# A change to a kernel

A Trainium2 kernel in raw Bass. Each change is traced through the code before it is run; then its result is given, and at the end why.

## The inputs

From the reference program:

~~~python
D_MODEL = 1024
BATCH = 1
SEQ = 512
DEPTH = 2
NORM_EPS = 1e-6
ROPE_BASE = 10000.0
RW_HEADS = 4
RW_HEAD_DIM = 64
RW_DIM = RW_HEADS * RW_HEAD_DIM
RW_DECAY_RANK = 32
RW_A_RANK = 32
RW_V_RANK = 32
RW_GATE_RANK = 64
RW_GN_EPS = 64e-5
RW_IN = 3 * RW_DIM + RW_DECAY_RANK + RW_A_RANK + RW_GATE_RANK
RET_HEADS = 4
RET_HEAD_DIM = 64
RET_DIM = RET_HEADS * RET_HEAD_DIM
RET_CHUNK = 128
RET_IN = 4 * RET_DIM
MLA_HEADS = 8
MLA_NOPE = 64
MLA_ROPE = 32
MLA_V = 64
MLA_Q_RANK = 384
MLA_KV_RANK = 256
MLA_DIM = MLA_HEADS * MLA_V
MLA_IN = MLA_Q_RANK + MLA_KV_RANK + MLA_ROPE
ATTN_BLOCK = 128
IN_DIM = RW_IN + RET_IN + MLA_IN
MIX_DIM = RW_DIM + RET_DIM + MLA_DIM
D_FF = -(-(8 * D_MODEL) // (3 * 256)) * 256
N_EVEN = (DEPTH + 1) // 2
N_ODD = DEPTH // 2
RG_WIDTH = D_MODEL
RG_HEADS = 8
RG_HEAD_DIM = RG_WIDTH // RG_HEADS
RG_CONV = 4
RG_C = 8.0
RG_CONV_LEFT = 2
SC_WIDTH = D_MODEL
SC_CONV = 3
SC_CONV_LEFT = 1
EVEN_IN = 2 * RG_WIDTH + 4 * SC_WIDTH
GLA_HEADS = 4
def setup_inputs(seed=0):
    out = dict(first_inputs(seed))
    for name, value in second_inputs(seed + 1).items():
        if name != "x":
            out[name + "_2"] = value
    return out
def setup_inputs(seed=0):
    import zlib
    import numpy as np
    out = dict(_drawn_inputs(seed))
    spreads = {}
    factors = {'rw_gn_b': 3.125,
     'rw_v0': 28.192,
     'mla_q_norm': 3.71,
     'rg_gate_b_2': 8.0,
     'rw_v1': 6.404,
     'rw_v2': 6.641}
    for name, (base, spread) in spreads.items():
        noise = np.random.default_rng([zlib.crc32(name.encode()), seed]).standard_normal(out[name].shape)
        drawn = base * np.exp(spread * noise) if base else spread * noise
        out[name] = jnp.asarray(drawn.astype(out[name].dtype))
    for name, factor in factors.items():
        out[name] = (out[name] * factor).astype(out[name].dtype)
    return out
~~~

## The kernel

This version passes the check below. Parts that the changes do not touch are left out, as marked.

~~~python
from collections import deque
from contextlib import ExitStack
import numpy as np
import concourse.bass as bass
from concourse import mybir
ALU = mybir.AluOpType
ACT = mybir.ActivationFunctionType
F32 = mybir.dt.float32
F32R = mybir.dt.float32r
I32 = mybir.dt.int32
AX_X = mybir.AxisListType.X
P = 128
D = 1024
T = 512
NT = T // P
DT = D // P
# ... lines 17 to 23 left out
RW_CHUNK = 64
# ... lines 25 to 36 left out
GLA_CHUNK = 64
# ... lines 38 to 79 left out
def constants():
# ... lines 81 to 92 left out
    at, to = (i % RW_CHUNK)[:, None], np.arange(RW_CHUNK)[None, :]
# ... lines 94 to 125 left out
        for half in range(2):
# ... lines 127 to 134 left out
        for half in range(2):
# ... lines 136 to 150 left out
        for half in range(2):
# ... lines 152 to 155 left out
        for half in range(2):
# ... lines 157 to 179 left out
        for half in range(2):
# ... lines 181 to 213 left out
        for half in range(2):
# ... lines 215 to 262 left out
        self.sem, self.value = None, 0
    def up(self, sem):
        self.given[id(sem)] = self.given.get(id(sem), 0) + 1
        self.sem, self.value = sem, self.given[id(sem)]
        return sem
    def next(self, sem, n=1):
        self.seen[id(sem)] = self.seen.get(id(sem), 0) + n
        return self.seen[id(sem)]
def two_blocks(nc, x_in, pos_in, slabs_in, par_in, small_in, gates_in, con_in, gain_in, out):
    with ExitStack() as ctx:
# ... lines 273 to 301 left out
        epsilon = sb("epsilon", [P, 5])
# ... lines 303 to 307 left out
        def A(t, n=1):
            return arena[:, t:t + n, :]
        FIRST_HALF = slice(0, DT * P)
        SECOND_HALF = slice(DT * P, 2 * DT * P)
        def R(t):
            return arena_split[:, t, :]
        def flat(t, n):
            return arena[:, t:t + n, :].rearrange("p a b -> p (a b)")
        def cst(name):
            o, n = CON[name]
            return con[:, o:o + n]
        def pr(name, m=0):
            o, _ = PAR[name]
            return par[:, o + m:o + m + 1]
# ... lines 322 to 330 left out
        high_ready, parts_ready = sem("high_ready"), sem("parts_ready")
        slab_loaded = [sem(f"slab_loaded{i}") for i in range(SLOTS)]
        psum_ready, act_released, dve_released = sem("psum_ready"), sem("act_released"), sem("dve_released")
        act_done, dve_done, pool_done = sem("act_done"), sem("dve_done"), sem("pool_done")
        released = {"act": act_released, "dve": dve_released}
        square_ready = sem("square_ready")
        residual_square_ready = sem("residual_square_ready")
        odd_squares_summed = sem("odd_squares_summed")
        square_used = sem("square_used")
        squares_summed = sem("squares_summed")
# ... lines 341 to 348 left out
        residual_ready = sem("residual_ready")
# ... lines 350 to 403 left out
        slab_index = {name: n for n, (name, _) in enumerate(plan)}
        split_slabs = [name for name, _ in plan]
        split_index = {name: n for n, name in enumerate(split_slabs)}
        HN_HIGH, HN_LOW = 31, 39
        FN_HIGH, FN_LOW = list(range(37, 45)), [10, 11, 12, 30, 31, 32, 47, 48]
        LAT_HIGH, LAT_LOW = [47, 48, 49, 50, 51], [25, 26, 27, 28, 52]
        HN_HIGHS, HN_LOWS = list(range(HN_HIGH, HN_HIGH + DT)), list(range(HN_LOW, HN_LOW + DT))
        MIX_ORDER = (4, 5, 6, 7, 2, 3, 0, 1)
        MIX_HIGH = {4: 33, 5: 34, 6: 35, 7: 36, 2: 45, 3: 46, 0: 25, 1: 26}
        EVEN_ORDER = (8, 9, 10, 11, 12, 13, 14, 0, 1, 2, 3, 4, 5, 6, 7, 15)
# ... lines 414 to 416 left out
        slab_group, slab_freed = {}, {}
        book = {}
# ... lines 419 to 461 left out
            return A((46, 28)[hd % 2])[:, 0, :]
        def gla_mix(m):
            return m // 2 + 4 * (m % 2)
        def token_h(j, n):
            if j < 2:
                return trig[:, 2 * j + n, :]
            o = CON["decay"][0] + (2 * (j - 2) + n) * T
# ... lines 469 to 480 stand in the diff
        def q_tile(hd):
            return (hd + MLA_H // 2) % MLA_H
        def probabilities(u):
            return A(47 + u % P_TILES)[:, 0, 0:(u % NT + 1) * P]
        def turned(l, hd):
            side = (ring_high_plain, ring_low_plain)[hd % 2]
            slot = (split_index[f"q_nope{l}"] + hd // 2) % SLOTS
            return side[:, slot, :].rearrange("p (j t) -> p j t", t=T)
        def finished(key):
            return book[key][0] + 1
        def bank(key):
            return banks[bank_of[key]]
# ... lines 493 to 495 left out
        def taken(key):
            _, who, count = book[key]
            return released[who], count
        block = ctx.enter_context(nc.Block())
        @block.tensor
        def _(pe):
            cnt = Count()
            def open_bank(key):
                n = rotation.popleft()
                if n in last_user:
                    _, who, count = book[last_user[n]]
                    pe.wait_ge(released[who], count)
                bank_of[key] = n
                return banks[n]
            def enter(key, owner):
                owned[owner].append(key)
                book[key] = (len(order), owner, len(owned[owner]))
                order.append(key)
                last_user[bank_of[key]] = key
                rotation.append(bank_of[key])
            def group(key, owner):
                b = open_bank(key)
                enter(key, owner)
                return b
# ... lines 520 to 533 left out
            def split_slab(name):
                slab_group[slab_index[name]] = len(order)
                n = split_index[name]
                pe.wait_ge(slab_split, n + 1)
                return ring_high[:, n % SLOTS, :], ring_low[:, n % SLOTS, :]
            def product(out, weight, right, start, stop):
                pe.matmul(out, weight[0], right[0], start=start, stop=False)
                pe.matmul(out, weight[0], right[1], start=False, stop=False)
                return pe.matmul(out, weight[1], right[0], start=False, stop=stop)
# ... lines 543 to 551 left out
            def split_tiles(pair_of_views, first, kt):
                high, low = pair_of_views
                return [(high[:, first + k * P:first + (k + 1) * P], low[:, first + k * P:first + (k + 1) * P])
                        for k in range(kt)]
# ... lines 556 to 562 left out
            hn_parts = parts(HN_HIGHS, HN_LOWS)
# ... lines 564 to 568 left out
            def pair(name, keys, owners, step=None, between=None, rights=None):
                for n, (key, owner) in enumerate(zip(keys, owners)):
                    split_gemm(key, owner, split_tiles(split_slab(name), n * DT * P, DT), rights or hn_parts,
                               step if n == 0 else None)
                    if n == 0 and between:
                        between()
            def parts_step(k):
                pe.wait_ge(parts_ready, cnt.next(parts_ready))
            def token_major(keys, names, width, between=None):
                held = [open_bank(key) for key in keys]
# ... lines 579 to 593 left out
            def norm_sum(tag):
                pe.wait_ge(ones_loaded, 16)
                pe.wait_ge(squares_summed, cnt.next(squares_summed))
                gemm(("ss", tag), "act", rows, [cst("ones")], [A(51)[:, 0, :]])
# ... lines 598 to 718 left out
            def rwkv(l, beside):
# ... lines 720 to 751 left out
                def turned_inverse(n, hp):
                    bk = group(("X", l, n, hp), "act")
# ... lines 754 to 769 left out
                def by_token(name, left, right, hp):
                    bk = group((name, l, hp), "act")
# ... lines 772 to 873 left out
                for c in range(1, NC - 1):
                    if c in (3, 5):
                        beside(2)
                    bk = group(("st", l, c), "dve")
# ... lines 878 to 911 left out
            for l in range(DEPTH):
# ... lines 913 to 939 left out
                mix = dict(zip(MIX_ORDER, parts([MIX_HIGH[k] for k in MIX_ORDER], MIX_ORDER)))
                def out_weights(m):
                    return split_tiles(split_slab(f"out{l}_{m // 2}"), (m % 2) * DT * P, DT)
                held = {}
                early = [(k, m) for k in MIX_ORDER[:-2] for m in range(2)]
                def out_product(k, m):
                    if m not in held:
                        held[m] = open_bank(("o", l, m)), out_weights(m)
                    bk, w = held[m]
# ... lines 949 to 974 left out
                for half in range(2):
                    for j in range(half * FH, (half + 1) * FH):
                        if j == 0:
                            both = split_slab(f"gu{l}_0")
                            split_gemm(("up", l, 0), "dve", split_tiles(both, DT * P, DT), fn_parts, parts_step)
                            norm_sum(("ffn", l))
                            split_gemm(("gate", l, 0), "act", split_tiles(both, 0, DT), fn_parts)
                            slab_group[slab_index[f"gu{l}_0"]] = len(order) - 1
                        else:
                            pair(f"gu{l}_{j}", [("gate", l, j), ("up", l, j)], ["act", "dve"], rights=fn_parts)
                    for m in range(DT):
                        split_gemm(("down", l, m, half), "dve", split_tiles(split_slab(f"down{l}_{m}_{half}"), 0, FH),
                                   parts(FF_HIGH, FF_LOW), parts_step if m == 0 else None)
            def norm_sum_both():
                pe.wait_ge(squares_summed, cnt.next(squares_summed))
                gemm(("ss", "even"), "act", rows, [cst("ones")], [A(10)[:, 0, :]])
                gemm(("ss", "final"), "act", rows, [cst("ones")], [A(51)[:, 0, :]])
# ... lines 992 to 1000 left out
            pair("even_xa_za0", [("xa", 0), ("za", 0)], ["dve", "act"], parts_step, norm_sum_both)
            for m in range(DT):
                if m:
                    rg_gates(m)
                pair(f"even_xb_gc{m}", [("xb", m), ("gc", m)], ["dve", "dve"])
                if m == 0:
                    rg_gates(0)
                if m < DT - 1:
# ... lines 1009 to 1042 stand in the diff
                pe.wait_ge(*taken(("gv", 0, NT - 1)))
                b = group("lr", "dve")
                for j in range(NT):
                    js = slice(j * P, (j + 1) * P)
                    mm = pe.transpose(b[:, js], A(GATE_TOKEN)[:, 0, js], cst("ident"))
                mm.then_inc(psum_ready, 1)
            def gla_gates(hd):
                pe.wait_ge(*taken("lr"))
                ways = [group(("gz", hd, d), "dve") for d in range(2)]
                o = GLR + hd * P
                for j in range(NT):
                    js = slice(j * P, (j + 1) * P)
                    for d, b in enumerate(ways):
                        r = slice(GATE_ROWS * d, GATE_ROWS * d + 1 + GATE_RANK)
                        mm = pe.matmul(b[:, js], A(24)[r, 0, js], small[r, o:o + P], start=(j == 0), stop=(j == NT - 1))
                mm.then_inc(psum_ready, 2)
            def gla_sums(hd):
                for d in range(2):
                    pe.wait_ge(*taken(("gz", hd, d)))
                ways = [group(("gc", hd, half), "act") for half in range(2)]
                for d in range(2):
                    for j in range(NT):
                        for half, b in enumerate(ways):
                            r = slice(GLA_CHUNK * half, GLA_CHUNK * (half + 1))
                            o = (d * NT + j) * GLA_CHUNK
                            mm = pe.matmul(b[:, o:o + GLA_CHUNK], gla_t(hd, d, 0)[r, j * P:(j + 1) * P],
                                           cst(("sum_forward", "sum_backward")[d])[r], start=(d == 0 and j == 0),
                                           stop=(d == 1 and j == NT - 1))
                mm.then_inc(psum_ready, 2)
            def values_of(n, between=None):
# ... lines 1073 to 1088 left out
                    mm = pe.matmul(b[:, :], cst("ones"), gla_square_tile(hd, eh), start=(eh == 0), stop=(eh == 1))
                mm.then_inc(psum_ready, 1)
            def gla_scores(hd):
                long, short = (group(("gs", hd, n), "dve") for n in range(2))
                early, late = slice(0, GLA_CHUNK), slice(GLA_CHUNK, P)
                for j in range(NT):
                    js = slice(j * P, (j + 1) * P)
                    ss = slice(j * GLA_CHUNK, (j + 1) * GLA_CHUNK)
# ... lines 1097 to 1173 left out
            mix = parts([16 + k for k in range(DT)], [gla_mix(k) for k in range(DT)])
            def token_mix(k, j):
                return [m[:, j * P:(j + 1) * P] for m in mix[k]]
            for n in range(2):
                w = []
                held = [group(("oo", j, n), "dve") for j in range(NT)]
# ... lines 1180 to 1203 left out
        def _(act):
            cnt = Count()
            f = act.activation
            def copy_out(key, dst, rows=slice(0, P), n=T, scale=1.0, func=ACT.Copy):
                act.wait_ge(psum_ready, finished(key))
                b = bank(key)
                f(dst, b[rows, 0:n], func, scale=scale).then_inc(cnt.up(act_released), 1)
            def inverse_root(key, to, n, eps=0):
                act.wait_ge(psum_ready, finished(key))
                b = bank(key)
                f(to, b[:, :], ACT.Ln, bias=epsilon[:, eps:eps + 1], scale=1.0 / n).then_inc(cnt.up(act_done), 1)
                act.wait_ge(cnt.sem, cnt.value)
                f(to, to, ACT.Exp, scale=-0.5).then_inc(cnt.up(act_released), 1)
# ... lines 1217 to 1225 left out
            def prepare(name, slabs=SLOTS):
                for n in range(len(splits), min(split_index[name] + slabs, len(split_slabs))):
                    slab, cols = plan[slab_index[split_slabs[n]]]
                    at = slab_index[slab]
                    act.wait_ge(slab_loaded[at % SLOTS], 16 * (at // SLOTS + 1))
                    if n >= SLOTS:
                        old = split_slabs[n - SLOTS]
                        act.wait_ge(*slab_freed.get(old, (psum_ready, slab_group[slab_index[old]] + 1)))
                    f(ring_high[:, n % SLOTS, 0:cols], ring[:, at % SLOTS, 0:cols],
                      ACT.Copy).then_inc(cnt.up(slab_high_ready), 1)
                    splits.append(slab)
# ... lines 1237 to 1248 left out
            for l in range(DEPTH):
# ... lines 1250 to 1261 left out
                if l == 0:
                    prepare(f"in{l}_k")
                    for n in range(2):
# ... lines 1265 to 1267 left out
                        f(trig[:, 2 * n + 1, :], trig[:, 2 * n, :], ACT.Sin,
                          scale=con[:, o + n:o + n + 1]).then_inc(cnt.up(act_done), 1)
# ... lines 1270 to 1290 left out
                for j in range(NT):
                    act.wait_ge(psum_ready, finished(("rv", l, j)))
                    b = bank(("rv", l, j))
                    f(A(KEY_TOKEN)[:, 0, j * P + 64:j * P + 96], b[:, RW_DIM:RV_WIDTH], ACT.Copy,
                      scale=rstd_token[:, j:j + 1]).then_inc(cnt.up(act_done), 1)
                    f(A(21 + j // 2)[:, 0, j % 2 * RW_DIM:(j % 2 + 1) * RW_DIM], b[:, 0:RW_DIM], ACT.Copy,
                      scale=rstd_token[:, j:j + 1]).then_inc(cnt.up(act_released), 1)
# ... lines 1298 to 1337 left out
                for u in range(MLA_H * NT + 4):
# ... lines 1339 to 1354 left out
                    if u < MLA_H * NT:
# ... lines 1356 to 1359 left out
                        f(probabilities(u), bank(("s", l, u))[:, 0:(u % NT + 1) * P], ACT.Exp, bias=stat[:, 1, u:u + 1],
                          scale=-1.0, accum_out=stat[:, 2, u:u + 1]).then_inc(cnt.up(act_released), 1)
# ... lines 1362 to 1446 left out
                act.wait_ge(square_used, cnt.next(square_used))
# ... lines 1448 to 1452 left out
                for half in range(2):
                    for j in range(half * FH, (half + 1) * FH):
                        prepare(f"gu{l}_{j}")
                        if l == 0 and j == 2:
                            act.wait_ge(lam_exp_ready, cnt.next(lam_exp_ready))
                            f(sp_t[:, 0, :], sp_t[:, 0, :], ACT.Exp, scale=-1.0).then_inc(cnt.up(lam_ready), 1)
# ... lines 1459 to 1468 left out
                for m in range(DT):
                    prepare(f"down{l}_{m}_1")
                    act.wait_ge(*taken(("down", l, m, 1)))
                    if l == DEPTH - 1:
                        if m >= 2:
                            act.wait_ge(gained_used, cnt.next(gained_used))
                        f(A(8 + m % 2)[:, 0, :], h[:, m, :], ACT.Square, scale=pr("final_norm", m)).then_inc(cnt.up(act_done), 1)
# ... lines 1476 to 1478 left out
                act.wait_ge(square_used, cnt.next(square_used))
# ... lines 1480 to 1483 left out
            def recurrence(m):
                for d in range(2):
                    for g in range(2):
# ... lines 1487 to 1490 left out
                        f(A(26 + 2 * d + g)[:, 0, :], b[:, :], ACT.Sigmoid,
                                     bias=pr("gate_b", (d * 2 + g) * DT + m)).then_inc(cnt.up(act_released), 1)
# ... lines 1493 to 1495 left out
                for d in range(2):
                    r = A(26 + 2 * d)[:, 0, :]
                    f(A(48 + d)[:, 0, :], r, ACT.Tanh, scale=splus[:, d * DT + m:d * DT + m + 1]).then_inc(cnt.up(act_done), 1)
                    f(rg_a(d), r, ACT.Exp, scale=sp_t[:, 1, d * DT + m:d * DT + m + 1]).then_inc(cnt.up(act_done), 1)
                act.wait_ge(cnt.sem, cnt.value)
                for d in range(2):
                    f(A(26 + 2 * d)[:, 0, :], rg_a(d), ACT.Square).then_inc(cnt.up(conv_padded), 1)
# ... lines 1503 to 1525 left out
            for k in EVEN_ORDER[0:7]:
                mix_high(k)
            act.wait_ge(psum_ready, finished(("zb", DT - 1)))
            act.wait_ge(mix_even_ready, cnt.next(mix_even_ready, 2))
            for k in EVEN_ORDER[7:11]:
                mix_high(k)
            scaled_silu(("zb", DT - 1), A(25)[:, 0, :])
            for k in EVEN_ORDER[11:15]:
                mix_high(k)
            prepare("even_out0")
# ... lines 1536 to 1558 stand in the diff
            def gla_logs(hd):
                for d in range(2):
                    act.wait_ge(psum_ready, finished(("gz", hd, d)))
                    z = gla_t(hd, d, 1)
                    f(z, bank(("gz", hd, d))[:, :], ACT.Abs).then_inc(cnt.up(act_done), 1)
                    act.wait_ge(cnt.sem, cnt.value)
                    f(z, z, ACT.Exp, scale=-1.0).then_inc(cnt.up(act_done), 1)
                    act.wait_ge(cnt.sem, cnt.value)
                    f(z, z, ACT.Ln, bias=1.0).then_inc(cnt.up(gla_log_ready), 1)
            def gla_exps(hd):
                for half in range(2):
                    act.wait_ge(psum_ready, finished(("gc", hd, half)))
                    for d in range(2):
                        cum = bank(("gc", hd, half))[:, d * 256:(d + 1) * 256].rearrange("p (j t) -> p j t", t=GLA_CHUNK)
                        end = GLA_CHUNK - 1 if d == 0 else 0
                        f(halves(gla_t(hd, d, 1))[:, :, half, :], cum, ACT.Exp, scale=1 / 16.0).then_inc(cnt.up(act_done), 1)
                        f(halves(gla_t(hd, d, 2))[:, :, half, :], cum, ACT.Exp, scale=-1 / 16.0).then_inc(cnt.up(act_done), 1)
                        filled = cnt.value
                        f(gla_dec[:, hd % 3, d, :].rearrange("p (j s) -> p j s", s=2)[:, :, half], cum[:, :, end],
                          ACT.Exp, scale=1 / 16.0).then_inc(cnt.up(act_released if d else act_done), 1)
                act.wait_ge(act_done, filled)
                for d in range(2):
                    middle = GLA_CHUNK - 1 if d == 0 else GLA_CHUNK
                    f(gla_pair(hd, d)[:, :, middle::P], cst("ones")[:, 0:2 * NT].rearrange("p (a j) -> p a j", a=2),
                      ACT.Copy).then_inc(cnt.up(gla_exps_ready), 1)
            def gla_values(n):
                skip = 2 * GATE_RANK if n == 0 else 0
                o = n * GV_WIDTH - 2 * GATE_RANK + skip
                for j in range(NT):
                    act.wait_ge(psum_ready, finished(("gv", n, j)))
                    b = bank(("gv", n, j))
                    if n == 0:
                        for d in range(2):
                            at = j * P + GATE_ROWS * d + 1
                            f(A(GATE_TOKEN)[:, 0, at:at + GATE_RANK], b[:, d * GATE_RANK:(d + 1) * GATE_RANK], ACT.Copy,
                              scale=rstd_token[:, j:j + 1]).then_inc(cnt.up(act_done), 1)
                    f(gv(j)[:, o:o + GV_WIDTH - skip], b[:, skip:GV_WIDTH], ACT.Copy,
                      scale=rstd_token[:, j:j + 1]).then_inc(cnt.up(act_released), 1)
# ... lines 1597 to 1620 left out
            def gla_out(hd):
                if hd >= 2:
                    act.wait_ge(gla_o_used, cnt.next(gla_o_used))
                for eh in range(2):
                    act.wait_ge(psum_ready, finished(("go", hd, eh)))
                    b = bank(("go", hd, eh))
                    f(gla_out_tile(hd, eh), b[:, :], ACT.Copy).then_inc(cnt.up(act_done), 1)
                    f(gla_square_tile(hd, eh), b[:, :], ACT.Square).then_inc(cnt.up(act_released), 1)
# ... lines 1629 to 1663 left out
            for n in range(2):
                for j in range(NT):
# ... lines 1666 to 1669 left out
                    if n == 0:
                        f(out_rstd[:, 0, j:j + 1], out_squares[:, j, 0:1], ACT.Identity, bias=epsilon[:, 0:1],
                          scale=1.0 / D).then_inc(cnt.up(act_done), 1)
                        if j == NT - 1:
                            prepare("odd_out1_0")
                    else:
                        f(out_rstd[:, 1, j:j + 1], out_squares[:, j, 1:2], ACT.Ln, bias=out_rstd[:, 0, j:j + 1],
                          scale=1.0 / D).then_inc(cnt.up(act_done), 1)
# ... lines 1678 to 1680 left out
        def _(dve):
            cnt = Count()
            tt, stt, ts, cp = dve.tensor_tensor, dve.scalar_tensor_tensor, dve.tensor_scalar, dve.tensor_copy
            MUL, ADD, SUB, MAX, MIN = ALU.mult, ALU.add, ALU.subtract, ALU.max, ALU.min
            def sum_squares(before=None):
                acc = A(51)[:, 0, :]
                for m in range(DT):
                    if before:
                        before(m)
                    dve.wait_ge(square_ready, cnt.next(square_ready))
                    sq = A(49 + m % 2)[:, 0, :]
                    sig = squares_summed if m == DT - 1 else square_used
                    if m:
                        dve.wait_ge(cnt.sem, cnt.value)
                        tt(acc, acc, sq, ADD).then_inc(cnt.up(sig), 1)
                    else:
                        cp(acc, sq).then_inc(cnt.up(sig), 1)
# ... lines 1698 to 1711 left out
            def prepare(name, slabs=SLOTS):
                for n in range(len(splits), min(split_index[name] + slabs, len(split_slabs))):
                    slab, cols = plan[slab_index[split_slabs[n]]]
                    at = slab_index[slab] % SLOTS
                    dve.wait_ge(slab_high_ready, cnt.next(slab_high_ready))
                    tt(ring_low[:, n % SLOTS, 0:cols], ring[:, at, 0:cols], ring_high[:, n % SLOTS, 0:cols].bitcast(F32),
                       SUB).then_inc(cnt.up(slab_split), 1)
                    splits.append(slab)
# ... lines 1720 to 1722 left out
            def gained_low(m, gain, dst, high):
                dve.wait_ge(high_ready, cnt.next(high_ready))
                stt(R(dst), h[:, m, :], gain, R(high).bitcast(F32), MUL, SUB).then_inc(cnt.up(parts_ready), 1)
# ... lines 1726 to 1739 left out
            def residual(key, slab_of, gain, highs, lows, gained=False):
                acc = A(51)[:, 0, :]
# ... lines 1742 to 1763 left out
            def recurrence_rates():
# ... lines 1765 to 1778 left out
                sq = stat[:, 0, 0:2 * DT]
# ... lines 1780 to 1795 left out
            for l in range(DEPTH):
# ... lines 1797 to 1927 left out
                between = {2 * NT: lambda: decay_scan(0), 4 * NT: lambda: decay_scan(1), 6 * NT: decay_before}
# ... lines 1929 to 2140 left out
            for m in range(DT):
                stt(h[:, m, :], h[:, m, :], pr("final_norm", m), A(28)[:, 0, :], MUL, MUL).then_inc(cnt.up(dve_done), 1)
# ... lines 2143 to 2148 left out
            def gated_inputs(m):
# ... lines 2150 to 2154 left out
                for d in range(2):
                    dve.wait_ge(conv_padded, cnt.next(conv_padded))
                    t = A(48 + d)[:, 0, :]
                    stt(t, A(26 + 2 * d)[:, 0, :], 1.0, t, ADD, MUL).then_inc(cnt.up(sqrt_ready), 1)
            def gated(m):
                for d in range(2):
# ... lines 2161 to 2165 left out
                    dve.tensor_tensor_scan(A(50 + d)[:, 0, step], rg_a(d)[:, step], i[:, step], 0.0,
                                                  MUL, ADD).then_inc(cnt.up(gated_ready if d else dve_done), 1)
                dve.wait_ge(gated_ready, m + 1)
                dve.wait_ge(cnt.sem, cnt.value)
                tt(A(50)[:, 0, :], A(50)[:, 0, :], A(51)[:, 0, :], ADD).then_inc(cnt.up(dve_done), 1)
                dve.wait_ge(cnt.sem, cnt.value)
                tt(A(m)[:, 0, :], A(50)[:, 0, :], A(21 + m % 2)[:, 0, :], MUL).then_inc(cnt.up(mix_even_ready), 1)
            def convolved(m):
# ... lines 2174 to 2177 left out
                ts(ua, xa[:, 0:T], pr("conv_w", m), pr("conv_b", m), MUL, ADD).then_inc(cnt.up(dve_done), 1)
                for k in range(1, 4):
                    dve.wait_ge(cnt.sem, cnt.value)
                    stt(ua, xa[:, k:k + T], pr("conv_w", k * DT + m), ua, MUL, ADD).then_inc(cnt.up(conv_ready if k == 3 else dve_done), 1)
# ... lines 2182 to 2184 left out
            def short_conv(m):
# ... lines 2186 to 2191 left out
                ts(c, xg[:, 0:T], pr("sc_w", m), None, MUL).then_inc(cnt.up(dve_done), 1)
                for k in range(1, 3):
                    dve.wait_ge(cnt.sem, cnt.value)
                    stt(c, xg[:, k:k + T], pr("sc_w", k * DT + m), c, MUL, ADD).then_inc(cnt.up(dve_done), 1)
# ... lines 2196 to 2199 left out
            for m in range(DT):
# ... lines 2201 to 2219 left out
                if last:
                    for k in EVEN_ORDER[0:7]:
# ... lines 2222 to 2225 left out
                if last:
                    for k in EVEN_ORDER[7:11]:
                        mix_low(k)
                dve.wait_ge(cnt.sem, cnt.value)
                dve.wait_ge(*taken(("zb", m)))
                tt(yb, yb, A(25)[:, 0, :], MUL).then_inc(cnt.up(silu_used), 1)
            for k in EVEN_ORDER[11:15]:
# ... lines 2233 to 2255 stand in the diff
            for m in range(8):
                dve.wait_ge(psum_ready, finished(("qk", m)))
                stt(A(m)[:, 0, :], bank(("qk", m))[:, :], P ** -0.5 if m < 4 else 1.0, rstd[:, :], MUL,
                    MUL).then_inc(cnt.up(dve_released), 1)
                prepare(f"odd_qk{m // 2}")
            dve.memset(A(GATE_TOKEN)[:, 0, :], 1.0).then_inc(cnt.up(gate_ones_ready), 1)
            norm_columns("odd")
            def gla_log_gates(hd):
                for d in range(2):
                    dve.wait_ge(gla_log_ready, cnt.next(gla_log_ready))
                    stt(gla_t(hd, d, 0), bank(("gz", hd, d))[:, :], 0.0, gla_t(hd, d, 1), MIN, SUB).then_inc(cnt.up(dve_released), 1)
            def gla_decayed(hd):
                for d in range(2):
                    dve.wait_ge(gla_exps_ready, cnt.next(gla_exps_ready))
                    kst, q, k = (gla_t(hd, d, i) for i in range(3))
                    dve.wait_ge(*taken(("qk", 7)))
# ... lines 2272 to 2285 left out
            def gla_masked(hd):
# ... lines 2287 to 2296 left out
                tt(within, bank(("gs", hd, 1))[:, 0:256].rearrange("p (j t) -> p j t", t=GLA_CHUNK),
                   cst("gla_short")[:, None, :].broadcast_to((P, NT, GLA_CHUNK)), MUL).then_inc(cnt.up(dve_released), 1)
                dve.wait_ge(cnt.sem, cnt.value)
                for half in range(2):
                    r = slice(GLA_CHUNK * half, GLA_CHUNK * (half + 1))
                    own = halves(pt)[r, :, half, :]
                    tt(own, own, within[r], ADD).then_inc(cnt.up(gla_pt_ready if half else dve_done), 1)
            def gla_states(hd):
                dve.wait_ge(psum_ready, finished(("gkv", hd, 0)))
                both = (flat(35, 3) if hd % 2 else ring_low_plain[:, OUT_SLOT, :])[:, 0:512]
                cp(both, bank(("gkv", hd, 0))[:, :]).then_inc(cnt.up(dve_released), 1)
                for step in range(1, NT - 1):
# ... lines 2309 to 2311 left out
                    for d in range(2):
                        j = step if d == 0 else NT - 1 - step
                        stt(gla_state(hd, d, step + 1), gla_state(hd, d, step), gla_through[:, hd % 3, d, j:j + 1],
                            b[:, d * 256:(d + 1) * 256], MUL, ADD).then_inc(cnt.up(dve_released if d else dve_done), 1)
            def gla_gated(hd):
                dve.wait_ge(*taken(("gss", hd)))
                for eh in range(2):
                    o = gla_out_tile(hd, eh)
                    stt(o, o, pr("gla_norm", eh), gla_root_tile(hd), MUL, MUL).then_inc(cnt.up(dve_done), 1)
# ... lines 2321 to 2324 left out
                if hd < 2:
                    dve.wait_ge(cnt.sem, cnt.value)
                    cp(stat[:, 0, 0:1], stat[:, 1, 0:1]).then_inc(cnt.up(gla_o_used), 1)
# ... lines 2328 to 2334 left out
            cp(A(24)[0:2 * GATE_ROWS, 0, :], bank("lr")[0:2 * GATE_ROWS, :]).then_inc(cnt.up(dve_released), 1)
# ... lines 2336 to 2376 left out
            for n in range(2):
                for j in range(NT):
# ... lines 2379 to 2383 left out
                    else:
                        dve.wait_ge(cnt.sem, cnt.value)
                        dve.wait_ge(out_rstd_ready, cnt.next(out_rstd_ready))
                        for half in range(2):
                            y = out_tile(j, half)
                            stt(y, y, out_rstd[:, 2, j:j + 1], token_h(j, half), MUL, ADD).then_inc(cnt.up(output_ready), 1)
        @block.gpsimd
        def _(pool):
            cnt = Count()
            total, sq = A(51)[:, 0, :], A(50)[:, 0, :]
            pool.wait_ge(slab_split, 1)
            for m in range(DT):
                pool.wait_ge(x_loaded[m // 2], 16)
                if m:
                    pool.wait_ge(cnt.sem, cnt.value)
                    pool.tensor_tensor(sq, h[:, m, :], h[:, m, :], ALU.mult).then_inc(cnt.up(pool_done), 1)
                    pool.wait_ge(cnt.sem, cnt.value)
                    pool.tensor_tensor(total, total, sq, ALU.add).then_inc(
                        cnt.up(squares_summed if m == DT - 1 else pool_done), 1)
                else:
                    pool.tensor_tensor(total, h[:, m, :], h[:, m, :], ALU.mult).then_inc(cnt.up(pool_done), 1)
            pool.wait_ge(con_loaded, 16)
            for l in range(DEPTH):
                for to, m in ((0, 1), (0, 2), (QT, QT + 1)):
# ... lines 2408 to 2410 left out
                    pool.tensor_tensor(A(to)[:, 0, :], A(to)[:, 0, :], A(m)[:, 0, :], ALU.add).then_inc(
# ... lines 2412 to 2420 left out
                if l:
                    pool.tensor_tensor(first, first, v, ALU.subtract).then_inc(cnt.up(pool_done), 1)
                    pool.wait_ge(*taken(("vgate", l, 1)))
                    pool.wait_ge(cnt.sem, cnt.value)
                    pool.tensor_tensor(first, first, gate, ALU.mult).then_inc(cnt.up(pool_done), 1)
                    pool.wait_ge(cnt.sem, cnt.value)
                    pool.tensor_tensor(v, v, first, ALU.add).then_inc(cnt.up(values_ready), 1)
# ... lines 2428 to 2435 left out
                pool.wait_ge(r_decayed, cnt.next(r_decayed))
                pool.wait_ge(k_decayed, l + 1)
                pool.wait_ge(inverse_ready, 2 * (l + 1))
                pool.tensor_tensor(chunked(27), chunked(12), end, ALU.mult).then_inc(cnt.up(k_carried), 1)
                pool.wait_ge(psum_ready, finished(("MV", l, 1)))
                for n in range(2):
                    diagonal = A(51 + n)[:, 0, :].rearrange("p (j a d) -> p j a d", a=2, d=RW_HD)
                    eye = cst("ident_heads")[:, None, None, :].broadcast_to((P, NT, 2, RW_HD))
# ... lines 2444 to 2457 stand in the diff
            sp.dma_start(h[:, 0:2, :], x_in[:, 0:2, :]).then_inc(x_loaded[0], 16)
            sp.dma_start(par[:, :], par_in).then_inc(par_loaded, 16)
            at = 0
            def turn(to, source, size, count, tiles, signal):
                for n in range(count):
                    o = n ^ 1
                    base = 64 if tiles == 1 else 0
                    sp.dma_start(A(to, tiles)[base + n * size:base + (n + 1) * size],
                                 A(source, tiles)[base + o * size:base + (o + 1) * size]).then_inc(signal, 16)
            layer_of = {f(l): (f, l) for l in range(DEPTH) for f in (krope_slot, ret_slot, qrope_slot)}
            for n, (name, cols) in enumerate(plan):
                where, l = layer_of.get(name, (None, None))
                if where is krope_slot:
                    sp.wait_ge(krope_scaled, l + 1)
                    turn(5, 30, 16, 2, 1, krope_turned)
                if where is ret_slot:
# ... lines 2474 to 2476 left out
                if where is qrope_slot:
# ... lines 2478 to 2532 left out
~~~

## The check

Each version is built for the chip and then run in the instruction-level simulator with its race detector on. The run must end, and the outputs must be finite and agree with the reference within bounds. A version can fail by a data race, a semaphore race, a deadlock, NaN or inf, wrong values, a read of memory that it has not written, or a refusal by the build. The simulator fills memory that was never written with NaN and refuses most reads of bytes that still belong to an earlier tile.

## Change 1, to the kernel above

~~~diff
--- before.py
+++ after.py
@@ -469,12 +469,14 @@
             return con[:, o:o + T]
         OUT_GAIN, OUT_TILE = 51, 8
         KEY_TOKEN, GATE_TOKEN = 6, 47
+        SUM_AFTER = 7
         def krope_slot(l):
             return f"q_nope{l}"
         def ret_slot(l):
             return f"kv_up{l}"
         def qrope_slot(l):
             return f"out{l}_1"
+        TOKENS = (slice(0, T // 2), slice(T // 2, T))
         T_OWNER = ("dve", "act", "act", "act")
         P_TILES = 6
         VALUE_UNITS = {0: (0,), 2: (1,), 4: (2, 3)}
@@ -1009,34 +1011,63 @@
                     pair(f"even_xa_za{m + 1}", [("xa", m + 1), ("za", m + 1)], ["dve", "act"])
                 pair(f"even_gb_zb{m}", [("gb", m), ("zb", m)], ["dve", "act"])
             mix = dict(zip(EVEN_ORDER, parts([EVEN_HIGH[k] for k in EVEN_ORDER], EVEN_ORDER)))
-            for m in range(DT):
+            for m in range(DT - 1):
                 w = split_tiles(split_slab(f"even_out{m}"), 0, 2 * DT)
                 split_gemm(("eo", m), "act", [w[k] for k in EVEN_ORDER], [mix[k] for k in EVEN_ORDER],
                            parts_step if m == 0 else None)
-            norm_sum("even_post")
+            def half_norm_sum(half):
+                ts = TOKENS[half]
+                pe.wait_ge(squares_summed, cnt.next(squares_summed))
+                b = group(("ss", "even_post", half), "act")
+                pe.matmul(b[:, ts], cst("ones"), A(51)[:, 0, ts], start=True, stop=True).then_inc(psum_ready, 1)
+            w = split_tiles(split_slab(f"even_out{DT - 1}"), 0, 2 * DT)
+            for half, ts in enumerate(TOKENS):
+                b = group(("eo", DT - 1, half), "act")
+                for n, k in enumerate(EVEN_ORDER):
+                    mm = product(b[:, ts], w[k], tuple(x[:, ts] for x in mix[k]), n == 0, n == 2 * DT - 1)
+                    if half and n == SUM_AFTER:
+                        half_norm_sum(0)
+                mm.then_inc(psum_ready, 1)
+            slab_group[slab_index[f"even_out{DT - 1}"]] = book["eo", DT - 1, 1][0]
             held = []
             for n in range(4):
-                w = split_tiles(split_slab(f"odd_qk{n // 2}"), n % 2 * DT * P, DT)
+                w = split_tiles(split_slab("odd_qk0"), n % 2 * DT * P, DT) if n < 2 else None
                 held.append((group(("qk", n), "dve"), w))
-            def odd_product(n, k):
+            def odd_product(n, half, k):
                 bk, w = held[n]
-                mm = product(bk[:, :], w[k], hn_parts[k], k == 0, k == DT - 1)
-                if k == DT - 1:
+                if w is None:
+                    w = split_tiles(split_slab("odd_qk1"), n % 2 * DT * P, DT)
+                    held[n] = bk, w
+                ts = TOKENS[half]
+                mm = product(bk[:, ts], w[k], tuple(x[:, ts] for x in hn_parts[k]), half == 0 and k == 0,
+                             half == 1 and k == DT - 1)
+                if half and k == DT - 1:
                     mm.then_inc(psum_ready, 1)
-            later = [(n, k) for k in range(DT) for n in (2, 3)]
             for k in range(DT):
                 parts_step(k)
                 for n in range(2):
-                    odd_product(n, k)
-                odd_product(*later.pop(0))
-            for n, k in later:
-                odd_product(n, k)
+                    odd_product(n, 0, k)
+                if k == 2:
+                    half_norm_sum(1)
+            later = [(n, half, k) for half in range(2) for k in range(DT) for n in (2, 3)]
+            for n, half, k in later[:2 * DT]:
+                odd_product(n, half, k)
+            del later[:2 * DT]
+            for k in range(DT):
+                parts_step(k)
+                for n in range(2):
+                    odd_product(n, 1, k)
+                if k < 4:
+                    odd_product(*later.pop(0))
+            for n, half, k in later:
+                odd_product(n, half, k)
             for n in range(2):
                 slab_group[slab_index[f"odd_qk{n}"]] = book["qk", 2 * n + 1][0]
             def odd_norm_sum():
-                pe.wait_ge(odd_squares_summed, 1)
+                pe.wait_ge(odd_squares_summed, 2)
                 gemm(("ss", "odd"), "act", rows, [cst("ones")], [A(8)[:, 0, :]])
-            pair("odd_qk2", [("qk", 4), ("qk", 5)], ["dve"] * 2, None, odd_norm_sum)
+            pair("odd_qk2", [("qk", 4), ("qk", 5)], ["dve"] * 2)
+            odd_norm_sum()
             pair("odd_qk3", [("qk", 6), ("qk", 7)], ["dve"] * 2)
             norm_columns("odd")
             def gate_rows():
@@ -1536,23 +1567,46 @@
             act.wait_ge(silu_used, cnt.next(silu_used))
             mix_high(EVEN_ORDER[15])
             act.preload_act_table_set(ROOTS)
-            def outputs(name, tag, slab_of, base):
-                for m in range(DT):
-                    prepare(slab_of(m))
-                    copy_out((name, m), A(base + m)[:, 0, :])
-                    if m >= 2:
-                        act.wait_ge(square_used, cnt.next(square_used))
-                    act.wait_ge(cnt.sem, cnt.value)
-                    f(A(49 + m % 2)[:, 0, :], A(base + m)[:, 0, :], ACT.Square).then_inc(cnt.up(square_ready), 1)
-                act.wait_ge(square_used, cnt.next(square_used))
-                if name == "eo":
+            for m in range(DT - 1):
+                prepare(f"even_out{m}")
+                copy_out(("eo", m), A(16 + m)[:, 0, :])
+                if m >= 2:
+                    act.wait_ge(square_used, cnt.next(square_used))
+                act.wait_ge(cnt.sem, cnt.value)
+                f(A(49 + m % 2)[:, 0, :], A(16 + m)[:, 0, :], ACT.Square).then_inc(cnt.up(square_ready), 1)
+            prepare(f"even_out{DT - 1}")
+            act.wait_ge(square_used, cnt.next(square_used))
+            def last_output(half):
+                ts = TOKENS[half]
+                act.wait_ge(psum_ready, finished(("eo", DT - 1, half)))
+                b = bank(("eo", DT - 1, half))
+                f(A(49 + (DT - 1) % 2)[:, 0, ts], b[:, ts], ACT.Square).then_inc(cnt.up(square_ready), 1)
+                f(A(16 + DT - 1)[:, 0, ts], b[:, ts], ACT.Copy).then_inc(cnt.up(act_released), 1)
+            def half_root(half):
+                ts = TOKENS[half]
+                act.wait_ge(psum_ready, finished(("ss", "even_post", half)))
+                to = A(52)[:, 0, ts]
+                f(to, bank(("ss", "even_post", half))[:, ts], ACT.Ln, bias=epsilon[:, 0:1], scale=1.0 / D).then_inc(
+                    cnt.up(act_done), 1)
+                act.wait_ge(cnt.sem, cnt.value)
+                f(to, to, ACT.Exp, scale=-0.5).then_inc(cnt.up(act_released), 1)
+            def odd_high(m, half):
+                ts = TOKENS[half]
+                act.wait_ge(residual_ready, cnt.next(residual_ready))
+                f(R(HN_HIGHS[m])[:, ts], h[:, m, ts], ACT.Copy, scale=pr("odd_pre", m)).then_inc(cnt.up(high_ready), 1)
+                f(A(m)[:, 0, ts], h[:, m, ts], ACT.Square).then_inc(cnt.up(residual_square_ready), 1)
+            last_output(0)
+            half_root(0)
+            for m in range(DT):
+                odd_high(m, 0)
+                if m == 1:
+                    last_output(1)
+                if m == 2:
                     prepare("odd_qk0")
-                inverse_root(("ss", tag), A(52)[:, 0, :], D)
-            outputs("eo", "even_post", lambda m: f"even_out{m}", 16)
+                if m == 4:
+                    half_root(1)
             for m in range(DT):
-                act.wait_ge(residual_ready, cnt.next(residual_ready))
-                f(R(HN_HIGHS[m]), h[:, m, :], ACT.Copy, scale=pr("odd_pre", m)).then_inc(cnt.up(high_ready), 1)
-                f(A(m)[:, 0, :], h[:, m, :], ACT.Square).then_inc(cnt.up(residual_square_ready), 1)
+                odd_high(m, 1)
             prepare("odd_qk2")
             inverse_root(("ss", "odd"), rstd[:, :], D)
             prepare("odd_qk3")
@@ -2233,23 +2287,47 @@
                 mix_low(k)
             prepare("even_out0")
             mix_low(EVEN_ORDER[15])
-            def post_norm(tag, gain, signal, slab_of, base, pre=None):
-                sum_squares(lambda m: prepare(slab_of(m)))
-                if pre:
-                    prepare("odd_qk0")
-                dve.wait_ge(*taken(("ss", tag)))
+            acc = A(51)[:, 0, :]
+            for m in range(DT - 1):
+                prepare(f"even_out{m}")
+                dve.wait_ge(square_ready, cnt.next(square_ready))
+                sq = A(49 + m % 2)[:, 0, :]
+                if m:
+                    dve.wait_ge(cnt.sem, cnt.value)
+                    tt(acc, acc, sq, ADD).then_inc(cnt.up(square_used), 1)
+                else:
+                    cp(acc, sq).then_inc(cnt.up(square_used), 1)
+            prepare(f"even_out{DT - 1}")
+            others_summed = cnt.value
+            def last_square(half):
+                ts = TOKENS[half]
+                dve.wait_ge(square_ready, cnt.next(square_ready))
+                dve.wait_ge(square_used, others_summed)
+                tt(acc[:, ts], acc[:, ts], A(49 + (DT - 1) % 2)[:, 0, ts], ADD).then_inc(cnt.up(squares_summed), 1)
+            def odd_input(half, between):
+                ts = TOKENS[half]
+                dve.wait_ge(*taken(("ss", "even_post", half)))
                 gained = []
                 for m in range(DT + 2):
                     if m < DT:
-                        y = A(base + m)[:, 0, :]
-                        stt(y, y, pr(gain, m), A(52)[:, 0, :], MUL, MUL).then_inc(cnt.up(dve_done), 1)
+                        y = A(16 + m)[:, 0, ts]
+                        if m == DT - 1:
+                            dve.wait_ge(*taken(("eo", m, half)))
+                        stt(y, y, pr("even_post", m), A(52)[:, 0, ts], MUL, MUL).then_inc(cnt.up(dve_done), 1)
                         gained.append(cnt.value)
                     if 1 <= m <= DT:
                         dve.wait_ge(dve_done, gained[m - 1])
-                        tt(h[:, m - 1, :], h[:, m - 1, :], A(base + m - 1)[:, 0, :], ADD).then_inc(cnt.up(signal), 1)
-                    if pre and m >= 2:
-                        gained_low(m - 2, pr(pre, m - 2), HN_LOWS[m - 2], HN_HIGHS[m - 2])
-            post_norm("even_post", "even_post", residual_ready, lambda m: f"even_out{m}", 16, "odd_pre")
+                        tt(h[:, m - 1, ts], h[:, m - 1, ts], A(16 + m - 1)[:, 0, ts], ADD).then_inc(cnt.up(residual_ready), 1)
+                    if m >= 2:
+                        k = m - 2
+                        dve.wait_ge(high_ready, cnt.next(high_ready))
+                        stt(R(HN_LOWS[k])[:, ts], h[:, k, ts], pr("odd_pre", k), R(HN_HIGHS[k])[:, ts].bitcast(F32), MUL,
+                            SUB).then_inc(cnt.up(parts_ready), 1)
+                    if m in between:
+                        between[m]()
+            last_square(0)
+            odd_input(0, {3: lambda: last_square(1), 4: lambda: prepare("odd_qk0")})
+            odd_input(1, {})
             prepare("odd_qk2")
             dve.wait_ge(*taken(("ss", "odd")))
             cp(stat[:, 0, 0:1], stat[:, 1, 0:1]).then_inc(cnt.up(rstd_token_ready), 1)
@@ -2444,14 +2522,13 @@
                     ends = decay_end[:, :, n::2].rearrange("p a j -> p j a")[:, :, :, None].broadcast_to((P, NT, 2, RW_HD))
                     pool.tensor_tensor(diagonal, eye, ends, ALU.mult).then_inc(cnt.up(end_diagonal_ready if n else pool_done), 1)
             total = A(8)[:, 0, :]
-            pool.wait_ge(residual_square_ready, DT)
-            for m in range(DT):
-                if m:
-                    pool.wait_ge(cnt.sem, cnt.value)
-                    pool.tensor_tensor(total, total, A(m)[:, 0, :], ALU.add).then_inc(
-                        cnt.up(odd_squares_summed if m == DT - 1 else pool_done), 1)
-                else:
-                    pool.tensor_copy(total, A(m)[:, 0, :]).then_inc(cnt.up(pool_done), 1)
+            pool.wait_ge(residual_square_ready, 2 * DT)
+            for half, ts in enumerate(TOKENS):
+                for m in range(1, DT):
+                    if m > 1:
+                        pool.wait_ge(cnt.sem, cnt.value)
+                    pool.tensor_tensor(total[:, ts], total[:, ts] if m > 1 else A(0)[:, 0, ts], A(m)[:, 0, ts],
+                                       ALU.add).then_inc(cnt.up(odd_squares_summed if m == DT - 1 else pool_done), 1)
         @block.sync
         def _(sp):
             cnt = Count()
~~~

### Trace

1. Hunks in order.
 - Constants: `SUM_AFTER = 7` and `TOKENS`, column halves 0:256 and 256:512.
 - PE: even_out 0..6 unchanged. even_out7 becomes groups ("eo",7,0) and ("eo",7,1), with ("ss","even_post",0) inside the second. qk0..3 run by halves, with ("ss","even_post",1) at k == 2. `odd_squares_summed` is waited for at 2, and the odd sum moves after qk5.
 - ACT: `last_output`, `half_root` and `odd_high` by halves, using tiles 49/50, 52, 16+m, HN_HIGHS and A(m).
 - DVE: running sum of 7 squares, `last_square`, and `odd_input` by halves.
 - Pool: waits for `2 * DT` and sums each half into A(8).

2. Bookkeeping. `enter` sets `book[key] = (len(order), owner, len(owned[owner]))` after appending to `owned`. So `finished(key)` is the key's position in `order` plus one. `taken(key)` is `released[who]` at the key's position among that owner's groups. Both presume that completions and releases happen in the order in which the groups are numbered. Do the new interleavings keep that order?

3. PE opening order. Let ("eo",7,0) have order index i and be ACT-owned group number a.
 - ("eo",7,1) is opened by `b = group(("eo", DT - 1, half), "act")` at the start of the half 1 trip: index i+1, ACT number a+1.
 - At n = 7, `half_norm_sum(0)` calls `group(("ss", "even_post", half), "act")`: index i+2, ACT number a+2.
 - qk0..3 take indices i+3..i+6, owner dve.
 - ("ss","even_post",1) takes index i+7, ACT number a+3.

4. Increment order of `psum_ready` on PE. The count before is i. eo7 half 0 makes it i+1. The sum for half 0 is issued at n = 7 and makes it i+2. eo7 half 1 ends at n = 15 and makes it i+3. On ACT, `last_output(0)` waits for i+1, which is met. `half_root(0)` waits for i+3, so it starts only when eo7 half 1 is also complete. `last_output(1)` waits for i+2, which a different group's completion meets. Does ACT read an unfinished bank there? It follows the i+3 wait on the same engine, so the bank is complete by then. This reordering delays but does not hang.

5. Release order on ACT. `last_output(0)` ends with `cnt.up(act_released)`, giving a. `half_root(0)` ends with Exp on `act_released`, giving a+1. Next comes the loop: `odd_high(0, 0)`, `odd_high(1, 0)`, and only after m == 1 `last_output(1)`, giving a+2. `half_root(1)` after m == 4 gives a+3.

6. The DVE side. `odd_input(0, ...)` begins with `dve.wait_ge(*taken(("ss", "even_post", 0)))`. By step 3 that is `act_released >= a+2`, but `half_root(0)` leaves it at a+1. ACT's next instruction is in `odd_high(0, 0)`: `act.wait_ge(residual_ready, cnt.next(residual_ready))`. The matching increment is DVE's `tt(h[:, m - 1, ts], ...)` at m = 1 inside `odd_input(0)`, behind the unmet wait. Can anything else raise `act_released`? It is raised by ACT's own instructions, and ACT is held before `last_output(1)`. Can a surplus of `residual_ready` let ACT through? The old section had DT waits against DT increments, so a surplus would have to come from earlier layers. Those lines are left out, but in the old code ACT's loop needed each wait to guard the matching write of h. This is a closed cycle between ACT and DVE.

7. Second place: `half_root(1)`. It waits for `finished(("ss", "even_post", 1))` = i+8. After that matmul the count is only i+4, because qk0..3 were opened earlier and have not incremented. qk0 increments at half 1, k = 7, after PE's `parts_step` waits for half 1 parts. DVE makes those in `odd_input(1)`, which first waits for `taken(("ss", "even_post", 1))`, released by `half_root(1)`. This is another closed cycle, even were the first one absent.

8. Third place: `others_summed = cnt.value` is taken after `prepare(f"even_out{DT - 1}")`. DVE's `prepare` does `.then_inc(cnt.up(slab_split), 1)`, and `up` overwrites `self.value`. If that call splits a slab, the number is `slab_split`'s count, while the wait is `dve.wait_ge(square_used, others_summed)`. The count of slabs by then (two layers of gu, down and the rest) would exceed the squares used. prepare looks SLOTS ahead and odd_qk slabs follow even_out7, so a split is likely. The full plan is left out, so this stays a probable earlier hang in `last_square(0)`.

9. Remaining places.
 - qk accumulation: `start` only at half 0, k 0. Half 1's columns have their bits cleared by that start, so their first write overwrites; on trn2 the Trainium skill's PSUM page says `first_mm` clears the bits of the whole bank on the quadrants the matmul writes, here all of them. Values hold.
 - Banks: each half of eo7 and each sum has its own bank, and `open_bank` waits for the last user of the one it takes.
 - Pool: SBUF tiles only. Per half, m = 1 adds A(0) and A(1), later trips wait for the previous one, and two increments match PE's wait for 2.
 - A(16+7) is written by `last_output` before DVE's `taken(("eo", 7, half))`, so no unwritten bytes are read there.
 - The half-width operands start at column 256, a 1024-byte offset, aligned for fp32.

10. Weighing. The cycle of step 6 does not depend on timing: PE opens eo7 half 1 before the sum, while ACT releases them in the other order with a DVE dependency between. Step 7 is equally certain, and step 8 would stop DVE slightly earlier in the same manner. No race or wrong value was found ahead of these. The forecast is a deadlock around the even_post norm.

Verdict before the run: it deadlocks (chance of passing: 3 in 100).

### Result

The version deadlocked.

~~~text
DeadlockException: Deadlock detected!
simulate(): machine quiescent with 37 timeline(s) still parked — deadlock:
  core 0 I-10078: parked on SemWait { wait: SyncWait { sync_type: semaphore, id: 130, ant_name: Some("squares_summed"), wait_mode: sem_ge_imm, wait_value: Some(6), wait_reg: None }, receive_overhead_ns: 12 }
  core 0 I-13552: parked on SemWait { wait: SyncWait { sync_type: semaphore, id: 120, ant_name: Some("psum_ready"), wait_mode: sem_ge_imm, wait_value: Some(655), wait_reg: None }, receive_overhead_ns: 8 }
  core 0 I-16691: parked on SemWait { wait: SyncWait { sync_type: semaphore, id: 129, ant_name: Some("square_used"), wait_mode: sem_ge_imm, wait_value: Some(145), wait_reg: None }, receive_overhead_ns: 7 }
[cut]
~~~

## Why change 1 failed

Another version passed the same check. Against the failing version:

~~~diff
--- before.py
+++ after.py
@@ -1022,17 +1022,18 @@
                 pe.matmul(b[:, ts], cst("ones"), A(51)[:, 0, ts], start=True, stop=True).then_inc(psum_ready, 1)
             w = split_tiles(split_slab(f"even_out{DT - 1}"), 0, 2 * DT)
             for half, ts in enumerate(TOKENS):
-                b = group(("eo", DT - 1, half), "act")
+                b = open_bank(("eo", DT - 1, half))
                 for n, k in enumerate(EVEN_ORDER):
                     mm = product(b[:, ts], w[k], tuple(x[:, ts] for x in mix[k]), n == 0, n == 2 * DT - 1)
                     if half and n == SUM_AFTER:
                         half_norm_sum(0)
+                enter(("eo", DT - 1, half), "act")
                 mm.then_inc(psum_ready, 1)
             slab_group[slab_index[f"even_out{DT - 1}"]] = book["eo", DT - 1, 1][0]
             held = []
             for n in range(4):
                 w = split_tiles(split_slab("odd_qk0"), n % 2 * DT * P, DT) if n < 2 else None
-                held.append((group(("qk", n), "dve"), w))
+                held.append((open_bank(("qk", n)), w))
             def odd_product(n, half, k):
                 bk, w = held[n]
                 if w is None:
@@ -1042,6 +1043,7 @@
                 mm = product(bk[:, ts], w[k], tuple(x[:, ts] for x in hn_parts[k]), half == 0 and k == 0,
                              half == 1 and k == DT - 1)
                 if half and k == DT - 1:
+                    enter(("qk", n), "dve")
                     mm.then_inc(psum_ready, 1)
             for k in range(DT):
                 parts_step(k)
@@ -2297,8 +2299,8 @@
                     tt(acc, acc, sq, ADD).then_inc(cnt.up(square_used), 1)
                 else:
                     cp(acc, sq).then_inc(cnt.up(square_used), 1)
+            others_summed = cnt.value
             prepare(f"even_out{DT - 1}")
-            others_summed = cnt.value
             def last_square(half):
                 ts = TOKENS[half]
                 dve.wait_ge(square_ready, cnt.next(square_ready))
~~~

The hang reported is in DVE's `last_square(0)`. `others_summed = cnt.value` stands after `prepare(f"even_out{DT - 1}")`, whose `cnt.up(slab_split)` overwrites `self.value`. The number kept is then the count given to `slab_split`, yet it is used in `dve.wait_ge(square_used, others_summed)`. That matches the parked wait `square_used` >= 145; the plan is not printed, so 145 itself cannot be recounted.

The adds that raise `squares_summed` stand behind that wait. I-10078, likely PE in `half_norm_sum(0)`, therefore parks at `squares_summed` >= 6. I-13552 at `psum_ready` >= 655 is likely ACT in `half_root(0)`: it needs i+3 while PE has given i+1, so i = 652.

Hunk 3 takes the value before `prepare`, which cures this. Alone it would not suffice (not run). In the failing version `taken(("ss", "even_post", 0))` asks for a+2 while ACT has released a+1, and `half_root(1)` asks for i+8 while PE has given i+4. Hunks 1 and 2 call `enter` at completion, so the numbers become a+1 and i+4, and both are met.

The deciding rule comes from the code: `up` keeps only the last semaphore's count. The repair is a real cure. A chip would hang too, since DVE waits for a count that none of its remaining predecessors gives.

The trace in hindsight. The forecast was right. Step 8 holds the reported cause, but the verdict rested on step 6. Step 10 ranked "The cycle of step 6" above it; the message shows DVE parked earlier, on `square_used`, at a count that is never reached rather than in a cycle. Step 8 left it "a probable earlier hang" because the plan is left out; the result settles that.

Steps 6 and 7 recount correctly, but this run did not reach them. The passing version has neither fault.

Step 9's "written by `last_output` before DVE's `taken(("eo", 7, half))`" is false for half 1. That wait is for a+1, which `half_root(0)` gives. The bytes are guarded by `taken(("ss", "even_post", 1))`, a+3, which follows `last_output(1)`.

To carry over. When a change saves a counter's last value for a later wait, check that no helper called between the last increment and the save raises another semaphore through the same counter. When groups are interleaved, compare the order in which they are numbered with the order in which they complete and are released.
